# A change to a kernel

A Trainium2 kernel in raw Bass. Each change is traced through the code before it is run; then its result is given, and at the end why.

## The inputs

From the reference program:

~~~python
D_MODEL = 1024
BATCH = 1
SEQ = 256
DEPTH = 2
N_BRANCH = 4
HEAD_DIM = 64
BRANCH_WIDTH = D_MODEL // N_BRANCH
N_HEADS = BRANCH_WIDTH // HEAD_DIM
NORM_EPS = 1e-6
RW_DECAY_LORA = 64
RW_AAA_LORA = 64
RW_GATE_LORA = 128
RW_DECAY_SCALE = 0.606531
RW_LN_EPS = 64e-5
SB_BLOCK = 128
RET_CHUNK = 128
RET_GN_EPS = 1e-5
ROPE_BASE = 10000.0
CONV_WIDTH = 31
CONV_LN_EPS = 1e-5
D_FF = 2816
N_EXPERTS = 8
TOP_K = 2
D_FF_EXPERT = 1408
MOE_BLOCK = 256
RW_IN = 3 * BRANCH_WIDTH + RW_DECAY_LORA + RW_AAA_LORA + RW_GATE_LORA
SB_IN = 3 * BRANCH_WIDTH
RET_IN = 4 * BRANCH_WIDTH
CONV_IN = 2 * BRANCH_WIDTH
N_IN = RW_IN + SB_IN + RET_IN + CONV_IN
MIX_SPLITS = [RW_IN, RW_IN + SB_IN, RW_IN + SB_IN + RET_IN]
RW_SPLITS = [BRANCH_WIDTH, 2 * BRANCH_WIDTH, 3 * BRANCH_WIDTH,
             3 * BRANCH_WIDTH + RW_DECAY_LORA, 3 * BRANCH_WIDTH + RW_DECAY_LORA + RW_AAA_LORA]
DEPTH_2 = 1
N_HEADS_2 = 8
N_KV_GROUPS = 2
GROUP_SIZE = N_HEADS_2 // N_KV_GROUPS
CMP_STRIDE = 16
def setup_inputs(seed=0):
    out = dict(first_inputs(seed))
    for name, value in second_inputs(seed + 1).items():
        if name != "x":
            out[name + "_2"] = value
    return out
def setup_inputs(seed=0):
    import zlib
    import numpy as np
    out = dict(_drawn_inputs(seed))
    spreads = {}
    factors = {'rw_w2': 3.013,
     'rw_k_k': 15.136,
     'rw_ln_b': 8.0,
     'sb_q_norm': 3.072,
     'sb_k_norm': 2.737,
     'conv_b': 7.087,
     'conv_ln_b': 8.0,
     'q_norm_gain_2': 8.0,
     'k_norm_gain_2': 8.0,
     'cmp_b1_2': 8.0,
     'lru_ba_2': 64.0,
     'lru_bx_2': 45.236,
     'rel_bias_2': 5.845}
    for name, (base, spread) in spreads.items():
        noise = np.random.default_rng([zlib.crc32(name.encode()), seed]).standard_normal(out[name].shape)
        drawn = base * np.exp(spread * noise) if base else spread * noise
        out[name] = __import__('jax').numpy.asarray(drawn.astype(out[name].dtype))
    for name, factor in factors.items():
        out[name] = (out[name] * factor).astype(out[name].dtype)
    return out
~~~

## The kernel

This version passes the check below. Parts that the changes do not touch are left out, as marked.

~~~python
import concourse.bass as bass
import numpy as np
from concourse import mybir
F32 = mybir.dt.float32
U32 = mybir.dt.uint32
I32 = mybir.dt.int32
F32R = mybir.dt.float32r
ALU = mybir.AluOpType
ACT = mybir.ActivationFunctionType
AX = mybir.AxisListType
P = 128
T = 256
TT2 = T // P
D = 1024
KD = D // P
LAYERS = 2
RING = 11
# ... lines 18 to 104 left out
    before = (same & (row < own)).astype(np.float32)
    upto = (same & (row <= own)).astype(np.float32)
# ... lines 107 to 123 left out
    def done(self, engine, name=None, by=1):
        self.count[engine] += by
        if name:
            assert (self.section, name) not in self.steps, name
            self.steps[self.section, name] = (engine, self.count[engine])
        return self.sem[engine], by
    def after(self, name, section=None):
        engine, n = self.known[section or self.section, name] if self.known is not None else ("pe", 1)
        return self.sem[engine], n
def program(nc, dram, known):
    plan = Plan(nc, known)
    after, done = plan.after, plan.done
    blk_in = [nc.alloc_semaphore(f"block_in_slot{s}") for s in range(RING)]
    blk_used = nc.alloc_semaphore("blocks_used")
    sb = lambda name, *dims: nc.alloc_sbuf_tensor(name, [P, int(np.prod(dims))], F32)[:, :]
    ring_at = -(-nc.sbuf_base // 32) * 32
    ring = sb("ring", RING, D).rearrange("p (s n) -> p s n", s=RING)
    ring_lo = nc.alloc_sbuf_tensor_at("ring_lo", [P, RING * D], F32R, offset=ring_at)[:, :].rearrange("p (s n) -> p s n", s=RING)
    cst = sb("cst", CN)
    x = sb("x_chan", KD, T).rearrange("p (k t) -> p k t", k=KD)
    sbr = lambda name, *dims: nc.alloc_sbuf_tensor(name, [P, int(np.prod(dims))], F32R)[:, :]
    w_hi = [sbr(f"weights_hi_{i}", D) for i in range(HIS)]
    h_hi, h_lo = (sbr(f"h_{part}", KD, T).rearrange("p (k t) -> p k t", k=KD) for part in ("hi", "lo"))
    wt = sb("expert_weights", 2, 8).rearrange("p (a e) -> p a e", a=2)
    parts = nc.alloc_sbuf_tensor("dense_parts", [P, 1], I32)[:, :]
    params = sb("mixer_params", LAYERS, PMAIN).rearrange("p (l n) -> p l n", l=LAYERS)
    router_gain = sb("router_times_gain", KD, EXPERTS).rearrange("p (k e) -> p k e", k=KD)
    token_rms = sb("token_rms_reciprocals", TT2)
    arena_at = -(-nc.sbuf_base // 32) * 32
    arena = sb("arena", 56152 - (RING + HIS) * D - CN - 3 * KD * T - LAYERS * PMAIN - KD * EXPERTS - TT2)
    banks = {n: nc.alloc_psum_tensor(f"bank_{n}", [P, 512], F32)[:, :] for n in ("P0", "P1", "Z0", "Z1", "O", "C", "Y", "X")}
# ... lines 155 to 157 left out
    C = lambda name, i=0, n=None: col(cst, CCOL, name, i, n)
    eps = lambda name: C("eps", EPS_COL[name], 1)
    ident = C("ident")
    env = dict(nc=nc, plan=plan, after=after, done=done, blk_in=blk_in, blk_used=blk_used, ring=ring, cst=cst, x=x, params=params, router_gain=router_gain, token_rms=token_rms,
               ring_lo=ring_lo, w_hi=w_hi, h_hi=h_hi, h_lo=h_lo, wt=wt, parts=parts, arena=arena, arena_at=arena_at, banks=banks, C=C, eps=eps, ident=ident, dram=dram, col=col)
# ... lines 163 to 168 left out
    env.update(sem=sem)
    routing, experts = gathered_sections(env)
    run_sections(env, load=load_section(env), mix0=mix_section(env, 0), dense=dense_section(env),
                 mix1=mix_section(env, 1), routing=routing)
    n_parts = nc.values_load(parts[0:1, :], min_val=0, max_val=EXPERTS)
    with nc.If(n_parts > 0):
        run_sections(env, overflow=overflow_section(env))
        nc.all_engine_barrier()
    run_sections(env, moe=experts, second=second_section(env))
# ... lines 178 to 208 left out
    cut.at = at
    return cut
def rounded(env, cut, name, a, n):
    start = -(-cut.at[0] // 8) * 8
    cut.at[0] = start + a * n
    assert cut.at[0] <= env["arena"].shape[1]
    t = env["nc"].alloc_sbuf_tensor_at(name, [P, a * n], F32R, offset=env["arena_at"] + 4 * start)
    return t[:, :].rearrange("p (a n) -> p a n", a=a)
def three_passes(pe, out, hi, lo, x_hi, x_lo, start, stop):
    pe.matmul(out, hi, x_hi, start=start, stop=False, skip_group_check=True)
    pe.matmul(out, hi, x_lo, start=False, stop=False, skip_group_check=True)
    return pe.matmul(out, lo, x_hi, start=False, stop=stop, skip_group_check=True)
# ... lines 221 to 229 left out
class Blocks:
    def __init__(self, env, pe, first, slots=None):
        self.env, self.pe, self.first, self.n, self.unreleased, self.splits = env, pe, first, 0, 0, 0
# ... lines 233 to 240 left out
    def split(self, k=KD):
        slot, part = (self.first + self.n) % RING, self.splits % len(self.slots)
        self.n += 1
        self.splits += 1
        self.pe.wait_ge(self.env["sem"]("blocks_lo_parts_written"), self.splits)
        return (self.slots[part].rearrange("p (k n) -> p k n", k=k),
                self.env["ring_lo"][:, slot, :].rearrange("p (k n) -> p k n", k=k))
    def unsplit(self, out, x, ahead=None):
        w = self.col()
        for k in range(KD):
# ... lines 251 to 253 left out
            if k == 0:
                self.release(mm)
        self.unreleased += 1
        return mm
    def two_tiles(self, bank, x_hi, x_lo, ready):
        weights = [self.split(), self.split()]
        for q in range(KD // 2):
            self.pe.wait_ge(*ready(q))
            for j, (hi, lo) in enumerate(weights):
                for k in (2 * q, 2 * q + 1):
                    mm = three_passes(self.pe, bank[:, j * T:(j + 1) * T], hi[:, k, :], lo[:, k, :], x_hi[:, k, :], x_lo[:, k, :],
                                      j + k == 0, k == KD - 1)
                    if j + k == 0:
                        self.release(mm)
        self.unreleased += 2
        return mm
    def release(self, mm):
        if self.unreleased:
            mm.then_inc(self.env["blk_used"], self.unreleased)
            self.unreleased = 0
    def flush(self, bank):
        self.release(self.pe.matmul(self.env["banks"][bank][0:1, 0:1], self.env["ident"][0:1, 0:1],
                                    self.env["ident"][0:1, 0:1], start=True, stop=True))
class HiParts:
    def __init__(self, env, a, first, blocks, section=None, slots=None, raw=0):
        self.raw = raw
        self.slots = slots or env["w_hi"]
        self.env, self.a, self.first, self.blocks, self.n = env, a, first, blocks, 0
        self.done = env["sem"]("blocks_hi_parts_written", section)
    def upto(self, count):
        env, a = self.env, self.a
        for i in range(self.n, min(count - self.raw, len(self.blocks))):
            n = self.first + self.blocks[i]
            slot = n % RING
            a.wait_ge(env["blk_in"][slot], (n // RING + 1) * 16)
            if i >= len(self.slots):
                a.wait_ge(env["blk_used"], self.first + self.blocks[i - len(self.slots)] + 1)
            elif self.first:
                a.wait_ge(env["blk_used"], self.first)
            a.activation(self.slots[i % len(self.slots)], env["ring"][:, slot, :], ACT.Copy)\
             .then_inc(self.done, 1)
            self.n = i + 1
class LoParts:
    def __init__(self, env, v, first, blocks, section=None, slots=None, raw=0):
        self.raw = raw
        self.slots = slots or env["w_hi"]
        self.env, self.v, self.first, self.blocks, self.n = env, v, first, blocks, 0
        self.hi_done = env["sem"]("blocks_hi_parts_written", section)
        self.done = env["sem"]("blocks_lo_parts_written", section)
    def upto(self, count):
        env, v = self.env, self.v
        for i in range(self.n, min(count - self.raw, len(self.blocks))):
            slot = (self.first + self.blocks[i]) % RING
            v.wait_ge(self.hi_done, i + 1)
            v.tensor_tensor(env["ring_lo"][:, slot, :], env["ring"][:, slot, :], self.slots[i % len(self.slots)].bitcast(F32),
# ... lines 309 to 315 stand in the diff
    after, done, ident, C = env["after"], env["done"], env["ident"], env["C"]
    cut = carver(env)
    cut.at[0] = SPARE_AT
    xin = cut(TT2, D)
    early = CCOL["headones"][0]
    def sync(sp):
# ... lines 322 to 347 left out
def mix_section(env, layer):
    nc, dram, x, banks, h_hi, h_lo = (env[n] for n in ("nc", "dram", "x", "banks", "h_hi", "h_lo"))
    after, done, C, eps, ident, col, plan = (env[n] for n in ("after", "done", "C", "eps", "ident", "col", "plan"))
    first = MIX1_AT if layer else 0
    P0, P1, Z0, Z1, BO, BC, BY, BX = (banks[n] for n in ("P0", "P1", "Z0", "Z1", "O", "C", "Y", "X"))
    pair = lambda b: b.rearrange("p (j t) -> p j t", j=2)
    quad = lambda b: b.rearrange("p (j t) -> p j t", j=4)
    cut = carver(env)
    prm = env["params"][:, layer]
# ... lines 357 to 375 left out
    cut.at[0] = region_at
# ... lines 377 to 380 left out
    cut.at[0] = max(cut.at[0], region_end)
    pv = praw.rearrange("p a b -> p (a b)")
    kp, kn, prev = (pv[:, i * 512:(i + 1) * 512].rearrange("p (j t) -> p j t", j=2) for i in range(3))
    vv, gg, bonus, sbq, sbk, sbo = (cut(2, T) for _ in range(6))
    values = cut(2, TT2, T)
    sbv, rv = values[:, 0], values[:, 1]
    rg, acc, scr = (cut(2, T) for _ in range(3))
    u = cut(2, PAD + T)
# ... lines 389 to 394 stand in the diff
    scaled, rgt = cut(SCALED, T), cut(2, T)
    uflat, rflat = u.rearrange("p j t -> p (j t)"), rv.rearrange("p a t -> p (a t)")
    exz = vv.rearrange("p j t -> p (j t)")[:, 0:384]
    at_ = uflat[:, 0:384]
    Se, rhsn = (rflat[:, i * P:(i + 1) * P].rearrange("p (j n) -> p j n", j=2) for i in range(2))
    pair_rows = [slice(j * HD, (j + 1) * HD) for j in range(2)]
# ... lines 401 to 406 left out
    if layer == 0:
        env.update(dense_squares=sqx2, dense_xg=gates[:, 1], dense_rms=az[:, 0:T])
# ... lines 409 to 412 left out
    def sync(sp):
        if layer:
            sp.wait_ge(*after("h2_lo_3", "mix0"))
        sp.dma_start(lora, dram["params"][layer][:, PMAIN:PN]).then_inc(env["sem"]("lora_weights_in"), 16)
        load_blocks(env, sp, first if layer else RING, first + MIX_BLOCKS)
    def gpsimd(g):
        if layer:
            g.wait_ge(*after("h2_lo_3", "mix0"))
        g.memset(praw[:, :, 0:1], 0.0).then_inc(*done("pool", "praw_zeroed"))
        if layer == 0:
# ... lines 423 to 440 left out
        if layer == 0:
            pair_sums(g, sqx2, lambda q: after(f"sqx2_{q}"), lambda q: done("pool", f"sq2_pair_{q}"))
    def tensor(pe):
        blocks = Blocks(env, pe, first)
        def project(bank, j, name=None):
            if blocks.n < RAW:
                return blocks.unsplit(bank[:, j * T:(j + 1) * T], xg, None if blocks.n else square_sum)
            hi, lo = blocks.split()
            for k in range(KD):
                if blocks.n == RAW + 1 and k % 2 == 0:
                    pe.wait_ge(*after(f"h_lo_{k // 2}"))
                mm = three_passes(pe, bank[:, j * T:(j + 1) * T], hi[:, k, :], lo[:, k, :], h_hi[:, k, :], h_lo[:, k, :],
                                  k == 0, k == KD - 1)
                if k == 0:
                    blocks.release(mm)
            blocks.unreleased += 1
            return mm
        def project_values():
            for b in range(4):
                hi, lo = blocks.split(2)
                for i in range(2):
                    k = 2 * b + i
                    for a in range(TT2):
                        s = slice(a * P, (a + 1) * P)
                        mm = three_passes(pe, (P0, P1)[a], h_hi[:, k, s], h_lo[:, k, s], hi[:, i, :], lo[:, i, :],
                                          k == 0, k == KD - 1)
                        if (i, a) == (0, 0):
                            blocks.release(mm)
                        if k == KD - 1:
                            mm.then_inc(*done("pe", f"p_values_{a}"))
                blocks.unreleased += 1
        def square_sum(q):
            for p in ([q], [0], [1, 2, 3], [], [])[1 + q if layer else 0]:
# ... lines 474 to 479 left out
        bank_of = [P0, P1]
        readers = {Z1.tensor.name: "x_rms"}
        def take(bank, reader):
            if bank.tensor.name in readers:
                pe.wait_ge(*after(readers[bank.tensor.name]))
            readers[bank.tensor.name] = reader
        turn = [0]
        def in_proj(name):
            bank = bank_of[turn[0] % 2]
            turn[0] += 1
# ... lines 490 to 492 left out
            mm.then_inc(*done("pe", "p_" + name))
# ... lines 494 to 509 left out
        if layer == 0:
# ... lines 511 to 516 left out
        take(BO, "g")
        pe.wait_ge(*after("lora_g_in"))
        for j in range(2):
            mm = pe.matmul(BO[:, j * T:(j + 1) * T], lora[:, 256 + j * P:256 + (j + 1) * P], pm[:, 5, :], start=True, stop=True)
# ... lines 521 to 534 left out
        pe.matmul(BX, C("headones"), flat(sbo), start=True, stop=True).then_inc(*done("pe", "sbq_ss"))
# ... lines 536 to 538 left out
        pe.matmul(BX, C("headones"), flat(sbo), start=True, stop=True).then_inc(*done("pe", "sbk_ss"))
        in_proj("rg")
        take(BO, "rot_q")
        pe.wait_ge(*after("rq_raw"))
        pe.matmul(BO, C("swap"), flat(rq), start=True, stop=True).then_inc(*done("pe", "swap_q"))
# ... lines 544 to 546 left out
        def gate(n):
            if n % 2 == 0:
                bank = bank_of[turn[0] % 2]
                take(bank, f"gate_{n // 2}")
            bank = bank_of[turn[0] % 2]
            mm = project(bank, n % 2)
            if n % 2:
                turn[0] += 1
                mm.then_inc(*done("pe", f"p_gate_{n // 2}"))
        def apply(branch, y, ready, ahead_of=None):
            pe.wait_ge(*after(ready))
            w = [blocks.next(), blocks.next()]
            for q in range(4):
                if ahead_of and q == 3:
                    ahead_of()
                bank = bank_of[turn[0] % 2]
                turn[0] += 1
                take(bank, f"applied_{branch}_{q}")
                for j in range(2):
                    d = 2 * q + j
# ... lines 567 to 572 stand in the diff
            blocks.unreleased += 2
        def grams(cp):
            z, o, chunks = (Z0, Z1)[cp % 2], (BO, BC)[cp % 2], (2 * cp, 2 * cp + 1)
            take(z, f"gram_{cp}")
            if cp == 0:
                take(BX, "M_0")
            for i, c in enumerate(chunks):
# ... lines 580 to 589 left out
            for i, c in enumerate(chunks):
# ... lines 591 to 622 left out
        def values_before():
            take(BX, "G10V")
            for c in range(NCH):
                for j, own in enumerate(pair_rows):
# ... lines 627 to 635 left out
        def attend(hh, values, weights, ready, out_name):
            b, j = (hh % 2) * HD, hh // 2
            pe.wait_ge(*after(ready))
            pe.matmul(BO[b:b + HD, j * T:(j + 1) * T], values[:, 0, hh * HD:(hh + 1) * HD], weights[:, 0:T],
                      start=True, stop=False, skip_group_check=True)
            pe.matmul(BO[b:b + HD, j * T + P:(j + 1) * T], values[:, 1, hh * HD:(hh + 1) * HD], weights[:, T:T + P],
# ... lines 642 to 644 left out
        def conv_moment(bank, reader, ready, src, name):
            take(bank, reader)
            pe.wait_ge(*after(ready))
# ... lines 648 to 655 left out
        take(BO, "ret_o")
# ... lines 657 to 686 left out
        apply("ret", rg, "ret_out")
        apply("conv", acc, "conv_out")
# ... lines 689 to 723 left out
        def outputs():
            take(BY, "y")
            y = by_chunk(BY)
            for c in range(1, NCH):
                for j, own in enumerate(pair_rows):
                    pe.matmul(y[own, c, :], KR[:, c, 1, own], S[:, c, j, :], start=(c == 1), stop=False, skip_group_check=True)
            pe.wait_ge(*after(f"sa_{NCH - 1}"))
            for c in range(NCH):
                for j, own in enumerate(pair_rows):
# ... lines 733 to 735 left out
        def gate_stream():
            for n in range(16, 32):
                if n % 2 == 0:
                    take(bank_of[turn[0] % 2], f"gate_{n // 2}")
                bank = bank_of[turn[0] % 2]
                hi, lo = blocks.split()
                for k in range(KD):
                    mm = three_passes(pe, bank[:, (n % 2) * T:(n % 2 + 1) * T], hi[:, k, :], lo[:, k, :], h_hi[:, k, :],
                                      h_lo[:, k, :], k == 0, k == KD - 1)
                    if k == 0:
                        blocks.release(mm)
                    if k == KD - 1:
                        blocks.unreleased += 1
                        if n % 2:
                            turn[0] += 1
                            mm.then_inc(*done("pe", f"p_gate_{n // 2}"))
                    yield
        stream = gate_stream()
        def gate_products(count):
            for _ in range(count):
# ... lines 756 to 762 stand in the diff
                scan_rhs(c)
            if c % 2 == 0:
                sb_z(hh)
            gate_products(4)
            scan_sa(c)
            if c % 2 == 1:
# ... lines 769 to 775 left out
        outputs()
        gate_products(16)
        def turn_y():
            for a in range(2):
                bank = (Z0, Z1)[a]
                take(bank, f"yT_{a}")
                pe.wait_ge(*after("yn"))
# ... lines 783 to 791 stand in the diff
            take(bank, f"x_{q}")
            for j in range(2):
                if q + j == 0:
                    blocks.unsplit(bank[:, 0:T], merged, lambda p: pe.wait_ge(*after(f"merged_{p}")))
                    continue
                hi, lo = blocks.split()
                for k in range(KD):
                    if q == 0 and k % 2 == 0:
                        pe.wait_ge(*after(f"m_lo_{k // 2}"))
                    mm = three_passes(pe, bank[:, j * T:(j + 1) * T], hi[:, k, :], lo[:, k, :], h_hi[:, k, :], h_lo[:, k, :],
                                      k == 0, k == KD - 1)
                    if k == 0:
                        blocks.release(mm)
                blocks.unreleased += 1
            mm.then_inc(*done("pe", f"p_x_{q}"))
        env[f"mix{layer}_blocks"] = blocks
    def scalar(a):
# ... lines 809 to 811 left out
        def act(out, in_, func, name=None, **kw):
            link(a.activation(out, in_, func, **kw), name)
        hi = HiParts(env, a, first, MIX_SPLIT, raw=RAW)
        if layer == 0:
            a.wait_ge(env["sem"]("early_constants_in", "load"), 16)
        act(small[:, 16:17], C("ones", 0, 1), ACT.Sqrt)
        for q in range(4):
            a.wait_ge(*(after(f"x_{q}", "dense") if layer else after(f"x_{2 * q + 1}", "load")))
            a.activation(sqx[:, 2 * q:2 * q + 2, :], x[:, 2 * q:2 * q + 2, :], ACT.Square).then_inc(*done("act", f"sqx_{q}"))
            if q == 0:
                a.wait_ge(env["sem"](f"params_{layer}_in", "load"), 16)
            if q == 0 or layer == 0:
                for k in (2 * q, 2 * q + 1):
                    a.activation(xg[:, k, :], x[:, k, :], ACT.Identity, scale=R("norm_mix", k))                     .then_inc(*done("act", f"xg_{q}" if k % 2 else None))
        if layer:
            hi.upto(RAW + 1)
        a.wait_ge(*after("ssx"))
        act(az[:, 0:T], Z1[:, 0:T], ACT.Sqrt, "x_rms", scale=1.0 / D, bias=eps("norm"))
        hi.upto(RAW + 2)
        def h_part(name, src):
            for q in range(4):
                a.wait_ge(*after(f"{src}_{q}"))
                act(h_hi[:, 2 * q:2 * q + 2, :], merged[:, 2 * q:2 * q + 2, :], ACT.Copy, f"{name}_{q}")
        h_part("h_hi", "h")
        hi.upto(RAW + 3)
        for q in range(2, 4):
            hi.upto(2 * q + 4)
            a.wait_ge(*after(f"p_rw_raw{q}"))
            act(praw[:, 2 * q:2 * q + 2, 1:T + 1], pair((P0, P1)[q % 2]), ACT.Copy, f"rw_raw{q}")
        hi.upto(12)
        a.wait_ge(*after("p_sbq_raw"))
        act(sbq, pair(P0), ACT.Copy, "sbq_raw")
        act(sbo, sbq, ACT.Square, "sbq_sq")
# ... lines 845 to 852 left out
        act(sbk, pair(P1), ACT.Copy, "sbk_raw")
# ... lines 854 to 863 left out
        act(kn, pair(BX), ACT.Sqrt, "kk_norm")
# ... lines 865 to 870 left out
        for i in range(2):
            a.wait_ge(*after(f"p_values_{i}"))
            act(values[:, :, i, :], pair((P0, P1)[i]), ACT.Copy, f"values_{i}")
        a.wait_ge(*after("lora_g"))
        act(gg, pair(BO), ACT.Copy, "g")
        hi.upto(20)
        a.wait_ge(*after("p_conv_a"))
        act(u[:, :, PAD:PAD + T], pair(P0), ACT.Copy, "conv_a")
        hi.upto(22)
        a.wait_ge(*after("p_conv_b"))
        act(acc, pair(P1), ACT.Tanh, "conv_b", scale=0.5)
# ... lines 882 to 894 left out
        act(sbqn, pair(BX), ACT.Sqrt, "sbq_rms", bias=eps("sbq"))
        act(sbo, sbk, ACT.Square, "sbk_sq")
        conv_taps(3)
        a.wait_ge(*after("p_rq_raw"))
        act(rq, pair(P0), ACT.Copy, "rq_raw")
# ... lines 900 to 902 left out
        act(rkk, pair(P1), ACT.Copy, "rk_raw")
        a.wait_ge(*after("sbk_ss"))
        act(sbkn, pair(BX), ACT.Sqrt, "sbk_rms", scale=1.0 / HD, bias=eps("norm"))
# ... lines 906 to 909 left out
        act(rg, pair(P0), ACT.Copy, "rg")
        act(rgt, rg, ACT.Tanh, "rg_th", scale=0.5)
        conv_taps(15)
        def gate(q):
            slot, d = (q // 4) % 2, 2 * (q % 4)
            a.wait_ge(*after(f"p_gate_{q}"))
            if q >= 8:
                a.wait_ge(*after(f"applied_{('conv', 'ret')[slot]}_3"))
            act(gates[:, slot, d:d + 2, :], pair((P1, P0)[gturn(q) % 2]), ACT.Tanh, f"gate_{q}", scale=0.5)
        gturn = lambda q: q if q < 8 else q + 8
        for cp in range(NCH // 2):
            hi.upto(28 + 2 * cp)
            a.wait_ge(*after(f"p_BK_{cp}"))
            act(BK[:, :, 2 * cp:2 * cp + 2, :], quad((BO, BC)[cp % 2]).rearrange("p (c w) n -> p w c n", w=2), ACT.Copy, f"BK_{cp}")
# ... lines 924 to 928 left out
        def m_copy(k):
            a.wait_ge(*after(f"p_M_{k}"))
            act(M[:, k % 2], by_chunk(BC), ACT.Copy, f"M_{k}")
# ... lines 932 to 940 left out
        act(rq, pair(BO), ACT.Copy, "ret_o")
# ... lines 942 to 945 left out
        act(G10V, by_chunk(BX), ACT.Copy, "G10V", scale=-1.0)
# ... lines 947 to 951 left out
        act(rq, pair(Z1), ACT.Sqrt, "ret_std", scale=1.0 / HD, bias=eps("gn"))
# ... lines 953 to 964 left out
        for c in range(NCH):
# ... lines 966 to 973 left out
                a.wait_ge(*after(f"sb_cum_{hh}"))
                if hh:
                    a.wait_ge(*after(f"sb_o_{hh - 1}"))
                act(at_, (Z0, Z1)[hh % 2][:, 0:384], ACT.Exp, f"sb_a_{hh}")
                hi.upto(47 + 3 * hh)
            if c not in (0, 4):
# ... lines 980 to 1004 stand in the diff
                act(gates[:, 1, k, :], x[:, k, :], ACT.Identity, f"xg2_{q}" if k % 2 else None, scale=R("norm_ffn", k))
        if layer == 0:
            env["dense_hi_parts"] = HiParts(env, a, DENSE_AT, range(RAW, DENSE_PARTS * EXP_BLOCKS), "dense", raw=RAW)
            env["dense_hi_parts"].upto(RAW + 1)
        a.wait_ge(*after("ssx2", "dense"))
        act(az[:, 0:T], Z1[:, 0:T], ACT.Sqrt, "x2_rms", scale=1.0 / D, bias=eps("norm"))
        h_part("h2_hi", "h2")
    def vector(v):
# ... lines 1013 to 1015 left out
        tt = lambda out, a0, a1, op, name=None: link(v.tensor_tensor(out, a0, a1, op), name)
# ... lines 1017 to 1020 left out
        MUL, ADD, SUB, MAX = ALU.mult, ALU.add, ALU.subtract, ALU.max
        lo = LoParts(env, v, first, MIX_SPLIT, raw=RAW)
        def h_part(name, hi_name, q):
            v.wait_ge(*after(f"{hi_name}_{q}"))
            k = slice(2 * q, 2 * q + 2)
            tt(h_lo[:, k, :], merged[:, k, :], h_hi[:, k, :].bitcast(F32), SUB, f"{name}_{q}")
# ... lines 1027 to 1035 left out
        def scaled_raw(q):
            v.wait_ge(*after(f"p_rw_raw{q}"))
            tt(praw[:, 2 * q:2 * q + 2, 1:T + 1], pair((P0, P1)[q]), az[:, 0:T].unsqueeze(1).broadcast_to([P, 2, T]), MUL,
               f"rw_raw{q}")
        v.wait_ge(env["sem"](f"params_{layer}_in", "load"), 16)
        if layer:
# ... lines 1042 to 1044 left out
        if layer:
            lo.upto(RAW + 1)
        v.wait_ge(*after("x_rms"))
        normed("norm_mix", "h", lambda: scaled_raw(0))
        lo.upto(RAW + 2)
        scaled_raw(1)
        lo.upto(RAW + 4)
        ts(w0h, R("w0", 0, 4), 0.5, None, MUL, name="w0h")
        v.wait_ge(*after("praw_zeroed"))
        for q in range(4):
            lo.upto((8, 9, 10, 11)[q])
            v.wait_ge(*after(f"rw_raw{q}"))
            tt(scr, praw[:, 2 * q:2 * q + 2, 0:T], praw[:, 2 * q:2 * q + 2, 1:T + 1], SUB)
# ... lines 1058 to 1069 left out
        if layer == 0:
# ... lines 1071 to 1073 left out
        tt(prev, cumL, sig, SUB, "cum")
        v.wait_ge(*after("tha"))
        ts(av, av, 0.5, 0.5, MUL, ADD)
        for j in range(2):
            ts(kp[:, j, :], av[:, j, :], 1.0, R("k_a", j), SUB, MUL)
# ... lines 1079 to 1106 left out
        tt(bonus, pair(BC), vv, MUL, "bonus")
# ... lines 1108 to 1133 left out
        tt(scr, pair(BO), sin, MUL, "rot_q")
# ... lines 1135 to 1137 left out
        tt(scr, pair(BC), sin, MUL, "rot_k")
# ... lines 1139 to 1147 left out
        for cp in range(NCH // 2):
            lo.upto(28 + 2 * cp)
            v.wait_ge(*after(f"p_gram_{cp}"))
            tt(G[:, 2 * cp:2 * cp + 2].rearrange("p c a n -> p c (a n)"), pair((Z0, Z1)[cp % 2]),
# ... lines 1152 to 1165 left out
        def inverse_add(k):
# ... lines 1167 to 1171 left out
            for j, own in enumerate(pair_rows):
# ... lines 1173 to 1181 left out
        def apply(branch, slot, banks2, pairs=range(4)):
            for q in pairs:
                v.wait_ge(*after(f"p_{branch}_{q}"))
                bank = pair(banks2[q % 2])
                last = branch == "rw"
                gt = gates[:, slot, 2 * q:2 * q + 2, :]
                out = merged[:, 2 * q:2 * q + 2, :]
                if branch == "ret":
                    stt(out, gt, 1.0, bank, ADD, MUL, f"applied_{branch}_{q}")
                else:
                    stt(scr, gt, 1.0, bank, ADD, MUL, f"applied_{branch}_{q}")
                    tt(out, out, scr, ADD, f"merged_{q}" if last else None)
                    if last and q:
                        h_part("m_lo", "m_hi", q - 1)
            if last:
                h_part("m_lo", "m_hi", 3)
# ... lines 1198 to 1215 left out
        stt(rkk, pair(Z0), -1.0 / HD, rq, MUL, ADD, "ret_xc")
# ... lines 1217 to 1244 left out
        apply("ret", 1, (P1, P0), range(1))
        sb_norm("sbk", 2)
        apply("ret", 1, (P1, P0), range(1, 2))
# ... lines 1248 to 1250 left out
        apply("ret", 1, (P1, P0), range(2, 4))
        apply("conv", 0, (P1, P0))
        for c in range(NCH):
# ... lines 1254 to 1274 left out
            if c % 2 == 0:
                z = (Z0, Z1)[hh % 2][:, 0:384]
                v.wait_ge(*after(f"sb_z_{hh}"))
                v.wait_ge(*after(f"sb_ln_{hh}"))
                stt(az, z, 0.0, exz, MAX, ADD, f"sb_sp_{hh}_raw")
                for o in (0, T):
                    tt(az[:, o:o + P], az[:, o:o + P], C("strictT"), MUL, f"sb_sp_{hh}" if o else None)
# ... lines 1282 to 1287 stand in the diff
        ts(small[:, 0:8], small[:, 0:8], 1.0 / HD, None, MUL)
# ... lines 1289 to 1318 stand in the diff
        if layer:
            return
        if layer == 0:
            env["dense_lo_parts"] = LoParts(env, v, DENSE_AT, range(RAW, DENSE_PARTS * EXP_BLOCKS), "dense", raw=RAW)
            env["dense_lo_parts"].upto(RAW + 1)
        v.wait_ge(*after("x2_rms"))
        normed("norm_ffn", "h2")
# ... lines 1326 to 1335 left out
def gathered_sections(env):
    x, wt, parts, banks, rg, rt = (env[n] for n in ("x", "wt", "parts", "banks", "router_gain", "token_rms"))
    after, done, C, eps, ident, col, plan = (env[n] for n in ("after", "done", "C", "eps", "ident", "col", "plan"))
    P0, P1, Z0, Z1, BO, BC, BY, BX = (banks[n] for n in ("P0", "P1", "Z0", "Z1", "O", "C", "Y", "X"))
# ... lines 1340 to 1342 left out
    x_banks = (BO, BC, Z0, Z1)
    gain = lambda k: col(env["params"][:, 1], PCOL, "norm_ffn", k, 1)
    cut = carver(env)
    xg = cut(KD, T)
    htm = [rounded(env, cut, f"tokens_{part}", TT2, D) for part in ("hi", "lo")]
# ... lines 1348 to 1354 left out
    chosen = rounded(env, cut, "chosen", TT2, EXPERTS)
    strictT, ones = (rounded(env, cut, f"rounded_{n}", 1, P)[:, 0, :] for n in ("strictT", "ones"))
    sel = rounded(env, cut, "selection", EXPERTS * TT2, CAP).rearrange("p (e a) s -> p e a s", a=TT2)
    back = rounded(env, cut, "slots_to_tokens", EXPERTS, T)
    env["overflow_at"] = cut.at[0]
    hE = [rounded(env, cut, f"gathered_{part}", EXPERTS * KD, CAP).rearrange("p (e k) s -> p e k s", k=KD)
          for part in ("hi", "lo")]
    sl, hid = cut(2, 256), cut(2, 256)
    hid_hi, hid_lo = (rounded(env, cut, f"expert_hidden_{part}", 4, CAP).rearrange("p (g i) s -> p g i s", g=2)
                      for part in ("hi", "lo"))
    y_hi, y_lo = (rounded(env, cut, f"expert_output_{part}", 1, D)[:, 0, :] for part in ("hi", "lo"))
# ... lines 1366 to 1368 left out
    env.update(gate_raw=dm, token_root=root, gate_diff=dm_scaled, expanded_x=xg, gate_exp=dm_exp, gates=g12, first=oh1, second=oh2, second_weights=over, rank=rank, tm_bank=None)
    cut.at[0] = PARAMS2_AT
# ... lines 1371 to 1373 left out
    tm_bank = lambda a, half: (BO, BC, BY, BX)[2 * a + half]
    env["tm_bank"] = tm_bank
    gather_banks = (Z0, Z1, BO, BY, P0, P1, BC, BX)
# ... lines 1377 to 1387 left out
    def routing_tensor(pe):
        def logits(q):
            for k in (2 * q, 2 * q + 1):
                for a in range(TT2):
                    mm = pe.matmul(Z1[:, a * 8:(a + 1) * 8], x[:, k, a * P:(a + 1) * P], rg[:, k, :], start=(k + a == 0),
                                   stop=(k == KD - 1), skip_group_check=True)
                    if k + a == 0:
                        env["mix1_blocks"].release(mm)
            if q == 3:
                mm.then_inc(*done("pe", "logits"))
        def turn(q):
# ... lines 1399 to 1407 left out
        for q in range(4):
            turn(q)
# ... lines 1410 to 1416 left out
    def routing_scalar(a):
# ... lines 1418 to 1420 left out
        a.activation(strictT, C("strictT"), ACT.Copy).then_inc(*done("act"))
        a.activation(ones, C("ones"), ACT.Copy).then_inc(*done("act", "rounded_ones"))
        a.activation(dm_exp, eps("norm").broadcast_to([P, 2]), ACT.Sqrt).then_inc(*done("act"))
        for half in range(2):
            a.wait_ge(*after(f"p_xT_{half}"))
            if half == 0:
                a.activation(htm[0][:, 0, 0:512], tm_bank(0, 0), ACT.Copy).then_inc(*done("act", "htm_hi_0_0"))
# ... lines 1428 to 1438 left out
    def routing_vector(v):
# ... lines 1440 to 1442 left out
        tt = lambda out, a0, a1, op, name=None: link(v.tensor_tensor(out, a0, a1, op), name)
# ... lines 1444 to 1447 left out
        MUL, ADD, SUB, MAX = ALU.mult, ALU.add, ALU.subtract, ALU.max
# ... lines 1449 to 1473 left out
        tt(dm, m2[:, :, 0], m1[:, :, 0], SUB, "gate_raw")
# ... lines 1475 to 1480 left out
    def tensor(pe):
        pe.wait_ge(*after("rank", "routing"))
        for n in range(2 * KD):
# ... lines 1484 to 1490 left out
            for part in range(2):
                if n in (0, 4):
                    pe.wait_ge(*after((f"htm_lo_{n // 4}_1" if part else f"htm_hi_{n // 4}_1")))
                for a in range(TT2):
                    mm = pe.matmul(gather_banks[n % 8][:, 0:QUAD * CAP], htm[part][:, a, k * P:(k + 1) * P],
                                   sel[:, g * QUAD:(g + 1) * QUAD, a, :], start=(part + a == 0), stop=(part + a == 2))
            mm.then_inc(*done("pe", f"p_hE_{n}"))
        blocks = Blocks(env, pe, MOE_AT, slots)
        def group(e, g, first, last):
            bank, rows = group_banks[g % 2], 8 // group_blocks(g)
            for b in range(first, last):
                hi, lo = blocks.split(rows)
                for i in range(rows):
                    k = b * rows + i
                    mm = three_passes(pe, bank[0:CAP, 0:2 * wide(g)], hE[0][:, e, k, :], hE[1][:, e, k, :], hi[:, i, :], lo[:, i, :],
                                      k == 0, k == KD - 1)
                    if i == 0:
                        blocks.release(mm)
                blocks.unreleased += 1
# ... lines 1510 to 1517 left out
        def down(e, f):
            hi, lo = blocks.split(2)
            pe.wait_ge(*after(f"hidT_lo_{e}_{f // 2}"))
            for half, bank in enumerate((BY, BX)):
                mm = three_passes(pe, bank[0:CAP, :], hid_hi[:, f // 2 % 2, f % 2, :], hid_lo[:, f // 2 % 2, f % 2, :],
                                  hi[:, half, :], lo[:, half, :], f == 0, f == FF_TILES - 1)
                if half == 0:
                    blocks.release(mm)
            if f == FF_TILES - 1:
                mm.then_inc(*done("pe", f"p_y_{e}"))
            blocks.unreleased += 1
        def scatter(e):
            for q in range(4):
                if q % 2 == 0:
                    pe.wait_ge(*after(f"y_lo_{e}_{q // 2}"))
                for j in range(2):
                    k = 2 * q + j
                    for y in (y_hi, y_lo):
                        mm = pe.matmul(x_banks[q][:, j * T:(j + 1) * T], y[0:CAP, k * P:(k + 1) * P], back[0:CAP, e, :],
                                       start=(e == 0 and j == 0 and y is y_hi),
                                       stop=(e == EXPERTS - 1 and j == 1 and y is y_lo), skip_group_check=True)
                        if e == EXPERTS - 1 and k == 0 and y is y_hi:
                            blocks.release(mm)
# ... lines 1541 to 1588 left out
        mm = pe.matmul(group_banks[0][0:8, 0:VEC], R2("rel", 0, 8)[0:BUCKETS + 1, :], R2("onehot", 0, VEC)[0:BUCKETS + 1, :],
                       start=True, stop=True)
        mm.then_inc(*done("pe", "p_vec"))
        scatter(EXPERTS - 1)
    EVENTS = [(3, "silu", 0), (5, "turn", 0), (7, "silu", 1), (11, "turn", 1), (13, "silu", 2), (17, "turn", 2), (19, "silu", 3),
              (23, "turn", 3), (25, "silu", 4), (27, "silu", 5), (27, "turn", 4), (29, "turn", 5)]
    def scalar(a):
        hi = env["expert_hi_parts"]
        a.activation(dm_exp, eps("norm").broadcast_to([P, 2]), ACT.Exp).then_inc(*done("act"))
        for half, t in ((0, 1), (1, 0), (1, 1)):
            a.activation(htm[0][:, t, half * 512:(half + 1) * 512], tm_bank(t, half), ACT.Copy)\
# ... lines 1600 to 1608 left out
        for e in range(EXPERTS):
            for n, kind, g in EVENTS:
# ... lines 1611 to 1618 left out
                else:
                    n_i = wide(g) // P
                    a.wait_ge(*after(f"p_hidT_{e}_{g}"))
                    a.activation(hid_hi[:, g % 2, 0:n_i, :],
                                 group_banks[g % 2][:, 0:n_i * CAP].rearrange("p (i s) -> p i s", i=n_i), ACT.Copy)\
# ... lines 1624 to 1626 left out
            for half, bank in enumerate((BY, BX)):
                a.activation(y_hi[0:CAP, half * 512:(half + 1) * 512], bank[0:CAP, :], ACT.Identity,
                             scale=slot_weight[0:CAP, e, 0:1]).then_inc(*done("act", f"y_hi_{e}_{half}"))
        a.wait_ge(*after("p_vec"))
        a.activation(vec[0:8, 0, 0:VEC], group_banks[0][0:8, 0:VEC], ACT.Copy).then_inc(*done("act", "vec"))
        env["second_hi_parts"] = HiParts(env, a, SEC_AT, SEC_SPLIT, "second", raw=RAW)
    def vector(v):
# ... lines 1634 to 1636 left out
        tt = lambda out, a0, a1, op, name=None: link(v.tensor_tensor(out, a0, a1, op), name)
# ... lines 1638 to 1641 left out
        MUL, ADD, SUB, MAX = ALU.mult, ALU.add, ALU.subtract, ALU.max
        lo = env["expert_lo_parts"]
# ... lines 1644 to 1654 left out
        for n in range(2 * KD):
# ... lines 1656 to 1667 left out
            v.scalar_tensor_tensor(out=hE[1][:, g * QUAD:(g + 1) * QUAD, k, :],
                                   in0=gather_banks[n % 8][:, 0:QUAD * CAP].rearrange("p (e s) -> p e s", e=QUAD), scalar=gain(k),
                                   in1=hE[0][:, g * QUAD:(g + 1) * QUAD, k, :].bitcast(F32), op0=MUL, op1=SUB)\
             .then_inc(*done("dve", f"hE_lo_{n}"))
        lo.upto(3)
        for e in range(EXPERTS):
            for n, kind, g in EVENTS:
# ... lines 1675 to 1688 left out
                else:
                    n_i = wide(g) // P
                    v.wait_ge(*after(f"hidT_hi_{e}_{g}"))
                    v.tensor_tensor(hid_lo[:, g % 2, 0:n_i, :],
                                    group_banks[g % 2][:, 0:n_i * CAP].rearrange("p (i s) -> p i s", i=n_i),
                                    hid_hi[:, g % 2, 0:n_i, :].bitcast(F32), SUB).then_inc(*done("dve", f"hidT_lo_{e}_{g}"))
            lo.upto((e + 1) * EXP_BLOCKS + BLOCK_LEAD)
            for half, bank in enumerate((BY, BX)):
                c = slice(half * 512, (half + 1) * 512)
                v.wait_ge(*after(f"y_hi_{e}_{half}"))
                v.scalar_tensor_tensor(out=y_lo[0:CAP, c], in0=bank[0:CAP, :], scalar=slot_weight[0:CAP, e, 0:1],
                                       in1=y_hi[0:CAP, c].bitcast(F32), op0=MUL, op1=SUB).then_inc(*done("dve", f"y_lo_{e}_{half}"))
        env["second_lo_parts"] = LoParts(env, v, SEC_AT, SEC_SPLIT, "second", raw=RAW)
# ... lines 1702 to 1707 left out
def dense_section(env):
    x, banks, h_hi, h_lo = (env[n] for n in ("x", "banks", "h_hi", "h_lo"))
    after, done, ident, plan = (env[n] for n in ("after", "done", "ident", "plan"))
# ... lines 1711 to 1714 left out
    cut = carver(env)
    cut.at[0] = SPARE_AT
    sl, hids = cut(3, T), cut(2, T)
    hid_hi, hid_lo = (rounded(env, cut, f"hidden_{part}", 3, T) for part in ("hi", "lo"))
    def sync(sp):
        load_blocks(env, sp, DENSE_AT, MIX1_AT)
    def tensor(pe):
        blocks = Blocks(env, pe, DENSE_AT)
# ... lines 1723 to 1726 left out
        def paired(p):
            pe.wait_ge(*after(f"sq2_pair_{p}", "mix0"))
            mm = pe.matmul(banks["Z1"][:, 0:T], env["C"]("ones"), squares[:, 2 * p, :], start=(p == 0), stop=(p == 3))
            if p == 0:
                env["mix0_blocks"].release(mm)
# ... lines 1732 to 1736 left out
        def up(f):
# ... lines 1738 to 1744 left out
            for i in range(2):
                if blocks.n < RAW:
                    mm = blocks.unsplit(bank[:, i * T:(i + 1) * T], xg, {0: square_sum, 1: last_squares}.get(blocks.n))
                    continue
                hi, lo = blocks.split()
                for k in range(KD):
                    if blocks.n == RAW + 1 and k % 2 == 0:
                        pe.wait_ge(*after(f"h2_lo_{k // 2}", "mix0"))
                    mm = three_passes(pe, bank[:, i * T:(i + 1) * T], hi[:, k, :], lo[:, k, :], h_hi[:, k, :], h_lo[:, k, :],
                                      k == 0, k == KD - 1)
                    if k == 0:
                        blocks.release(mm)
                blocks.unreleased += 1
            mm.then_inc(*done("pe", f"tile_{f}"))
        def down(f):
            hi, lo = blocks.split()
            pe.wait_ge(*after(f"hid_lo_{f}"))
            last = f == tiles - 1
            for d in range(KD):
                mm = three_passes(pe, out_banks[d // 2][:, (d % 2) * T:(d % 2 + 1) * T], hi[:, d, :], lo[:, d, :],
                                  hid_hi[:, f % 3, :], hid_lo[:, f % 3, :], f == 0 and d % 2 == 0, last and d % 2 == 1)
                if d == 0:
                    blocks.release(mm)
# ... lines 1768 to 1771 left out
            blocks.unreleased += 1
# ... lines 1773 to 1779 left out
    def scalar(a):
        hi = env["dense_hi_parts"]
        hi.upto(RAW + 2)
# ... lines 1783 to 1791 left out
    def vector(v):
        lo = env["dense_lo_parts"]
        lo.upto(RAW + 2)
# ... lines 1795 to 1836 left out
    cut = carver(env)
    h = cut(KD, T)
    cut.at[0] = env["overflow_at"]
# ... lines 1840 to 1949 left out
def second_section(env):
    nc, dram, x, banks, h_hi, h_lo = (env[n] for n in ("nc", "dram", "x", "banks", "h_hi", "h_lo"))
    after, done, C, eps, ident, col, plan = (env[n] for n in ("after", "done", "C", "eps", "ident", "col", "plan"))
    P0, P1, Z0, Z1, BO, BC, BY, BX = (banks[n] for n in ("P0", "P1", "Z0", "Z1", "O", "C", "Y", "X"))
    pair = lambda b: b.rearrange("p (j t) -> p j t", j=2)
    cut = carver(env)
    cut.at[0] = PARAMS2_AT
    prm = cut(QN)
    cut.at[0] = 0
# ... lines 1959 to 1971 left out
    cut.at[0] = -(-cut.at[0] // 8) * 8
# ... lines 1973 to 2007 left out
    cut.at[0] = uc_at
    gated_hi = rounded(env, cut, "gated_hi", 4, T)
    cut.at[0] = uc_at + 3 * 4 * T
# ... lines 2011 to 2045 left out
    def tensor(pe):
        blocks = Blocks(env, pe, first)
        turn, readers = [0], {}
        def take(bank, reader):
            if bank.tensor.name in readers:
                pe.wait_ge(*after(readers[bank.tensor.name]))
            readers[bank.tensor.name] = reader
# ... lines 2053 to 2061 left out
        def tile(bank, j, waits=None):
# ... lines 2063 to 2096 left out
        tile(BO, 1).then_inc(*done("pe", "p_kvc"))
# ... lines 2098 to 2246 left out
        def rows(name, src, ready):
            pe.wait_ge(*after(ready))
            w = [blocks.next() for _ in range(4)]
            for i in range(4):
# ... lines 2251 to 2259 left out
                mm.then_inc(*done("pe", f"p_{name}_{i}"))
# ... lines 2261 to 2276 left out
        def turn_out(bank, reader, tiles):
# ... lines 2278 to 2282 left out
            mm.then_inc(*done("pe", f"p_{reader}_out"))
# ... lines 2284 to 2296 left out
    def scalar(a):
# ... lines 2298 to 2300 left out
        def act(out, in_, func, name=None, **kw):
            link(a.activation(out, in_, func, **kw), name)
        hi = env["second_hi_parts"]
# ... lines 2304 to 2374 left out
        a.activation(gl[:, 0:2, :], pair(P1), ACT.Tanh, scale=0.5).then_inc(*done("act", "gl0_th"))
# ... lines 2376 to 2390 left out
        a.activation(gl[:, 2:4, :], pair(P0), ACT.Tanh, scale=0.5).then_inc(*done("act", "gl1_th"))
# ... lines 2392 to 2413 left out
        def probT_copy(n):
# ... lines 2415 to 2417 left out
            a.activation(probT[n % 2], (BC, BY)[n % 2][:, 0:384], ACT.Copy).then_inc(*done("act", f"probT_{n}"))
# ... lines 2419 to 2442 left out
        for name, bank, d, n in (("x_0", Z0, 0, 2), ("x_1", Z1, 2, 2), ("x_2", BC, 4, 2), ("x_30", Z0, 6, 1)):
            hi.upto(51 if d else 49)
            a.wait_ge(*after(f"p_{name}_out"))
            a.activation(ysb[:, :, d * P:(d + n) * P], bank[:, 0:TT2 * n * P].rearrange("p (a n) -> p a n", a=2), ACT.Copy)\
             .then_inc(*done("act", f"{name}_out"))
    def vector(v):
# ... lines 2449 to 2451 left out
        tt = lambda out, a0, a1, op, name=None: link(v.tensor_tensor(out, a0, a1, op), name)
# ... lines 2453 to 2456 left out
        MUL, ADD, SUB, MAX = ALU.mult, ALU.add, ALU.subtract, ALU.max
        lo = env["second_lo_parts"]
# ... lines 2459 to 2645 left out
        for name, gate in (("yb", mg), ("ya", mga)):
            for i in range(4):
                if name == "ya" and i:
                    h_part("m_lo", "m_hi", sqx, i - 1)
                v.wait_ge(*after(f"p_{name}_{i}"))
# ... lines 2651 to 2785 left out
    _, steps = build(None)
    nc, _ = build(steps)
    return _run(nc, [arrays], core_ids=[0]).results[0]["out"]
~~~

## The check

Each version is built for the chip and then run in the instruction-level simulator with its race detector on. The run must end, and the outputs must be finite and agree with the reference within bounds. A version can fail by a data race, a semaphore race, a deadlock, NaN or inf, wrong values, a read of memory that it has not written, or a refusal by the build. The simulator fills memory that was never written with NaN and refuses most reads of bytes that still belong to an earlier tile.

## Change 1, to the kernel above

~~~diff
--- before.py
+++ after.py
@@ -309,7 +309,7 @@
                             ALU.subtract).then_inc(self.done, 1)
             self.n = i + 1
 RAW = 4
-MIX_SPLIT = [n for n in range(RAW, 74) if n not in (42, 43, 44, 45, 60, 61, 64, 65, 66)]
+MIX_SPLIT = [n for n in range(RAW, 74) if n not in (42, 43, 44, 45, 66)]
 SEC_SPLIT = [*range(RAW, 11), 15, 16, 21, 22, *range(23, 51), *range(55, 63)]
 def load_section(env):
     nc, dram, x, ring, banks = env["nc"], env["dram"], env["x"], env["ring"], env["banks"]
@@ -389,6 +389,7 @@
     az = cut(384)
     dec = cut(2, NCH)
     w0h, small = cut(4), cut(64)
+    y_hi, y_lo = (rounded(env, cut, f"mix{layer}_y_{part}", 2, T) for part in ("hi", "lo"))
     assert cut.at[0] <= SPARE_AT, cut.at[0]
     cut.at[0] = SPARE_AT
     sbqn, sbkn = cut(2, T), cut(2, T)
@@ -567,6 +568,24 @@
                     for c in range(2):
                         mm = pe.matmul(bank[:, j * T:(j + 1) * T], w[c][:, d * P:(d + 1) * P], y[:, c, :],
                                        start=(c == 0), stop=(c == 1))
+                        if c == 0:
+                            blocks.release(mm)
+                mm.then_inc(*done("pe", f"p_{branch}_{q}"))
+            blocks.unreleased += 2
+        def apply_split(branch, ready, ahead_of=None):
+            pe.wait_ge(*after(ready))
+            w = [blocks.split(), blocks.split()]
+            for q in range(4):
+                if ahead_of and q == 3:
+                    ahead_of()
+                bank = bank_of[turn[0] % 2]
+                turn[0] += 1
+                take(bank, f"applied_{branch}_{q}")
+                for j in range(2):
+                    for c, (hi, lo) in enumerate(w):
+                        d = 2 * q + j
+                        mm = three_passes(pe, bank[:, j * T:(j + 1) * T], hi[:, d, :], lo[:, d, :], y_hi[:, c, :], y_lo[:, c, :],
+                                          c == 0, c == 1)
                         if c == 0:
                             blocks.release(mm)
                 mm.then_inc(*done("pe", f"p_{branch}_{q}"))
@@ -756,7 +775,7 @@
                 next(stream)
         pe.wait_ge(*after("TI_4"))
         pe.wait_ge(*after("sbk_n"))
-        take(BO, "sb_out")
+        take(BO, "sb_lo")
         for c in range(NCH):
             hh = c // 2
             if c:
@@ -783,9 +802,9 @@
                 for i in range(4):
                     mm = pe.transpose(bank[0:HD, i * P:(i + 1) * P], yst[:, 4 * a + i, :], ident)
                 mm.then_inc(*done("pe", f"p_yT_{a}"))
-        apply("sb", sbo, "sb_out", turn_y)
+        apply_split("sb", "sb_lo", turn_y)
         gate_products(16)
-        apply("rw", gg, "rw_out")
+        apply_split("rw", "rw_lo")
         for q in range(4):
             bank = bank_of[turn[0] % 2]
             turn[0] += 1
@@ -980,25 +999,31 @@
                 gate(8 + (c - 1 if c < 4 else c - 2))
         hi.upto(56)
         a.wait_ge(*after("sb_o_3"))
-        act(sbo, pair(BO), ACT.Copy, "sb_out")
+        act(y_hi, pair(BO), ACT.Copy, "sb_hi")
+        hi.upto(57)
         a.wait_ge(*after("y_var"))
         act(small[:, 8:16], small[:, 0:8], ACT.Sqrt, "y_std", scale=1.0 / HD, bias=eps("rwln"))
+        hi.upto(58)
         act(small[:, 16:17], C("ones", 0, 1), ACT.Tanh)
         gate(14)
-        hi.upto(58)
+        hi.upto(59)
         a.wait_ge(*after("p_yT_1"))
         for hh in range(4):
             a.activation(*y_turned(1, hh), ACT.Copy).then_inc(*done("act", "yT_1" if hh == 3 else None))
-        hi.upto(59)
+        hi.upto(61)
+        a.wait_ge(*after("p_sb_3"))
+        a.wait_ge(*after("rw_out"))
+        act(y_hi, gg, ACT.Copy, "rw_hi")
+        hi.upto(62)
         gate(15)
-        hi.upto(61)
+        hi.upto(65)
         h_part("m_hi", "merged")
         if layer:
-            hi.upto(67)
+            hi.upto(71)
             return
         act(small[:, 16:17], C("ones", 0, 1), ACT.Sqrt)
         for q in range(4):
-            hi.upto(61 + 2 * q)
+            hi.upto(65 + 2 * q)
             a.wait_ge(*after(f"x_{q}"))
             act(sqx2[:, 2 * q:2 * q + 2, :], x[:, 2 * q:2 * q + 2, :], ACT.Square, f"sqx2_{q}")
             for k in (2 * q, 2 * q + 1):
@@ -1282,6 +1307,8 @@
             else:
                 lo.upto(47 + 3 * hh)
         lo.upto(56)
+        v.wait_ge(*after("sb_hi"))
+        tt(y_lo, pair(BO), y_hi.bitcast(F32), SUB, "sb_lo")
         v.wait_ge(*after("p_y"))
         link(v.tensor_copy(yst, by_chunk(BY)), "y")
         link(v.tensor_reduce(small[:, 0:8], yst, AX.X, ADD))
@@ -1289,30 +1316,34 @@
         tt(yst, yst, small[:, 0:8].unsqueeze(2).broadcast_to([P, NCH, HD]), SUB)
         tt(ysq, yst, yst, MUL)
         link(v.tensor_reduce(small[:, 0:8], ysq, AX.X, ADD), "y_var")
+        lo.upto(57)
         v.wait_ge(*after("y_std"))
         link(v.reciprocal(small[:, 8:16], small[:, 8:16]))
         tt(yst, yst, small[:, 8:16].unsqueeze(2).broadcast_to([P, NCH, HD]), MUL, "yn")
+        lo.upto(58)
         apply("sb", 0, (P0, P1), (0,))
-        lo.upto(57)
+        lo.upto(59)
         apply("sb", 0, (P0, P1), (1, 2))
         v.wait_ge(*after("p_yT_0"))
         for hh in range(4):
             v.tensor_copy(*y_turned(0, hh)).then_inc(*done("dve", "yT_0" if hh == 3 else None))
-        lo.upto(58)
         v.wait_ge(*after("yT_0"))
         v.wait_ge(*after("yT_1"))
         for j in range(2):
             ts(yT[:, j, :], yT[:, j, :], R("rw_ln_w", j), R("rw_ln_b", j), MUL, ADD)
         tt(yT, yT, bonus, ADD)
         tt(gg, gg, yT, MUL, "rw_out")
+        lo.upto(60)
+        v.wait_ge(*after("rw_hi"))
+        tt(y_lo, gg, y_hi.bitcast(F32), SUB, "rw_lo")
         apply("sb", 0, (P0, P1), (3,))
-        lo.upto(59)
+        lo.upto(62)
         apply("rw", 1, (P1, P0))
         if layer:
             tt(env["router_gain"], R("router", 0, 64).rearrange("p (k e) -> p k e", k=KD),
                R("norm_ffn", 0, 8).unsqueeze(2).broadcast_to([P, KD, EXPERTS]), MUL, "router_gain")
         for q in range(4):
-            lo.upto(61 + 2 * q)
+            lo.upto(65 + 2 * q)
             v.wait_ge(*after(f"p_x_{q}"))
             xs = x[:, 2 * q:2 * q + 2, :]
             stt(xs, pair((P1, P0)[q % 2]), 0.5, xs, MUL, ADD, f"x_{q}")
~~~

### Trace

1. Hunks in order.
   - `MIX_SPLIT` now drops only 42-45 and 66, so blocks 60, 61, 64 and 65 become split blocks.
   - `y_hi` and `y_lo` are new F32R tiles `[P, 2, T]` in the arena.
   - `apply_split` is a new tensor function on P0/P1.
   - `take(BO, "sb_lo")` replaces `"sb_out"`.
   - `apply_split` replaces `apply` for sb and rw.
   - Scalar: `sb_hi` and `rw_hi` are new, and the `hi.upto` counts change.
   - Vector: `sb_lo` and `rw_lo` are new, and the `lo.upto` counts change.

2. Index map. The list is 4..41 (indices 0-37), 46..65 (38-57) and 67..73 (58-64), 65 entries in all. `upto(c)` reaches index c-5. So 56 ends at block 59, 57 is 60, 58 is 61, 59 is 62, 60 is 63, 61 is 64, 62 is 65, 65 is 69, and 69 is the last. The old list put 61 at block 69 as well. Tensor consumes 46..59 (gates), 60-61 (sb), 62-63 (gates), 64-65 (rw), 66 unsplit, then 67.. in that order. The part index `self.splits % len(self.slots)` agrees with `i % len(self.slots)`.

3. Space. `y_hi` and `y_lo` add 2 x 512 floats, 4096 bytes per partition, below `SPARE_AT`. Neither `SPARE_AT` nor the preceding total is printed, so the sum cannot be formed. The allocation names carry the layer and do not collide.

4. Operands. `act(y_hi, pair(BO), ACT.Copy)` reads PSUM on ScalarE and writes SBUF. `tt(y_lo, pair(BO), y_hi.bitcast(F32), SUB)` has one PSUM input, and the Trainium skill's PSUM page allows VectorE at most one. `hi[:, d, :]` is a 128-column slice of a 1024-wide slot, the same columns as `w[c][:, d * P:(d + 1) * P]`. For j=1, `start` clears the bits of the whole bank, but the j=0 half is finished by then and its data stays. Legal.

5. Does BO get two readers at once? Scalar copies it after `sb_o_3`; vector waits `sb_hi` before subtracting. Tensor's next `take` of BO would wait `sb_lo`. Whether a left-out line still asks for `"sb_out"` is not visible.

6. Reuse of `y_hi`: scalar waits `p_sb_3` and `rw_out` before `act(y_hi, gg, ...)`. The sb products waited on `sb_lo`, so vector's read of the old `y_hi` is also over. `y_lo` is rewritten after `rw_hi`, hence after `p_sb_3`. `gg` read after write on vector is covered by `rw_hi`, which follows `rw_out`. No race.

7. Does the sb phase move? Scalar's part copy i waits `blk_used >= first + blocks[i - len(slots)] + 1`; `len(slots)` is `HIS`, defined in left-out lines. Releases happen at the first product of the following block. Take HIS = 3.
   - Index 52 (block 60) needs 57, and index 53 (61) needs 58: both are released while the gates run.
   - Vector's `lo.upto(57)` and `lo.upto(58)` follow, then tensor's two splits pass.
   - Index 54 (62) needs 59, released by the first sb product.
   - Indices 55 and 56 (63, 64) need 60 and 61, released by block 62's first product; its lo part came from `lo.upto(59)`.
   - Block 63's lo part is `lo.upto(60)`, after `rw_out`, which needs `yT_1`; scalar issued that before `hi.upto(61)`.
   - Index 57 (65) needs 62, released by block 63's first product.

   This phase completes. With HIS = 2, index 53 would need 59, released only by the sb product that itself needs index 53, so HIS is at least 3 for any progress.

8. The rw phase. Scalar: `gate(15)`, `hi.upto(65)`, then `h_part("m_hi", "merged")`. `hi.upto(65)` must finish indices 58, 59 and 60 (blocks 67, 68, 69) before `m_hi_0` exists. With HIS = 3, index 58 needs block 63, released by the first rw product. Index 59 needs block 64, `blk_used >= first + 65`.

9. When is 64 released? `apply_split` does `blocks.unreleased += 2` at its end, so 64 and 65 are released by the first product of `unsplit` for block 66. Before that product tensor must finish rw q=0..3 and pass `take(bank, "x_0")`. Banks alternate: rw q=2 waits `applied_rw_0`, q=3 waits `applied_rw_1`, and `x_0` waits `applied_rw_2`.

10. Vector in `apply("rw", ...)`: q=0 gives `applied_rw_0` and `merged_0`. q=1 gives `applied_rw_1` and `merged_1`, then `if last and q: h_part("m_lo", "m_hi", q - 1)` waits `m_hi_0`. So `applied_rw_2` comes only after `m_hi_0`. Scalar holds `m_hi_0` behind index 59, index 59 waits for block 64's release, that release waits for `applied_rw_2`, and that waits for `m_hi_0`. The cycle closes.

11. Dependence on HIS. With 4, index 59 needs 63 (free) but index 60 needs 64: the same cycle. With 5, index 60 needs 63 and no cycle forms. In the passing code `hi.upto(61)` was index 56 on the old list, with 62, 63, 67, 68, 69 at 52..56. It needed block 63 at HIS = 3 and 62 at HIS = 4, both released by the first rw product; the raw rw blocks took no slots. The change keeps block 69 as target while putting 64 and 65 into the slot rotation.

12. Which HIS is likely? It is not printed. The earlier lookahead (`hi.upto(20)` before `p_conv_a`, 22 before `p_conv_b`, steps of 3 per head) keeps a few blocks ahead and fits 3 or 4 slots. The new staging, 59 before `p_yT_1` and 61 before `p_sb_3`, also fits 3. Five 4 KiB slots cannot be excluded.

13. Weighing. Data ordering of `y_hi`, `y_lo` and BO closes. The only fault found is the circular wait among scalar's `hi.upto(65)`, tensor's release of block 64 and vector's `m_hi_0`. It holds on every schedule if HIS is 3 or 4. The forecast is a hang in layer 0's mixer, just after rw's second pair, with a pass left open for a larger HIS.

Verdict before the run: it deadlocks (chance of passing: 30 in 100).

### Result

The version deadlocked.

~~~text
DeadlockException: Deadlock detected!
simulate(): machine quiescent with 15 timeline(s) still parked — deadlock:
  Core 0: PE waits for DVE, DVE waits for ACT, ACT waits for PE.
  The program has branches, so an instruction said to be still to come may never run.
  Core 0: PE is stuck at I-2951 (EventSemaphore, just before kernel.py:253): dve_steps (Sem102) is 245 and must be >= 247. DVE I-9245 (TensorT
~~~

## Trying a fix

Step 10 found this cycle. PE stands before line 253, in `unsplit`, likely at the `x_0` take: `dve_steps` 245 is `merged_1`, 246 `m_lo_0`, 247 `applied_rw_2`. The message is cut after DVE's instruction. `m_hi` must precede parts that need blocks 64 and 65 released.

~~~diff
--- before.py
+++ after.py
@@ -1017,6 +1017,7 @@
         hi.upto(62)
         gate(15)
+        hi.upto(63)
+        h_part("m_hi", "merged")
         hi.upto(65)
-        h_part("m_hi", "merged")
         if layer:
             hi.upto(71)
~~~

`hi.upto(63)` stops at block 67, whose slot needs at most block 63, released by the first rw product with three or four slots. The `m_hi` copies then free vector, `applied_rw_2` arrives, and block 66's first product releases 64 and 65 for blocks 68 and 69. Vector's `lo.upto(65)` waits for those without a cycle. Later targets need only blocks already reached. A race or value fault hidden behind the hang remains possible. Chance of passing: 85 in 100.

The patched version passed the check.

The pass confirms that the cycle is gone with `m_hi` copied before blocks 68 and 69; the patched version was not run on a chip. The patch cures the fault and keeps the whole change. It gives up copying those two hi parts ahead of `m_hi`. The `hi.upto(65)` of change 1 stays, and both paths after it ask for at least as much. Releasing 64 and 65 just behind the last rw product, ahead of the `x_0` take, would be another place; it was not tried.

## Why change 1 failed

The deciding rule is in `HiParts.upto`: ScalarE runs in order, so a copy may wait only for a release that does not depend on work queued behind it on ScalarE. Before the change the raw rw blocks took no slots, so the same lookahead asked for nothing released after the rw products. A chip would hang as well: the waits are real semaphore waits in in-order queues.

The trace in hindsight. Steps 8 to 10 decided it. One false step: 11 says blocks 63 and 62 were "both released by the first rw product". Block 62 was released earlier, by block 63's own first product in `gate_stream`; of the two, only 63 waited for the rw product. Step 12 was a guess about `HIS`. The hang rules out 5 or more. Step 7 had already excluded 2, and the patched version's pass agrees, since index 58 would then need block 64. Step 5's doubt about `"sb_out"` and step 3's unformed space sum are settled by the build and the pass. Step 13's layer 0 is likely, not named by the message.

To carry over. When blocks join a slot rotation, recount for each `upto` target which earlier block must be released, and check that its releasing product does not depend on work the same engine queues after that call.
